# A change to a kernel

A Trainium2 kernel in Tile for eight cores. Each change is traced through the code before it is run; then its result is given, and at the end why.

## The inputs

From the reference program:

~~~python
D_MODEL = 1024
BATCH = 1
SEQ = 512
DEPTH = 1
SSM_EXPAND = 2
SSM_D_INNER = SSM_EXPAND * D_MODEL
SSM_HEAD_DIM = 64
SSM_N_HEADS = SSM_D_INNER // SSM_HEAD_DIM
SSM_N_GROUPS = 8
SSM_D_STATE = 128
SSM_CHUNK = 128
SSM_CONV_DIM = SSM_D_INNER + 2 * SSM_N_GROUPS * SSM_D_STATE
GDN_HEAD_K = 128
GDN_HEAD_V = 128
GDN_N_QK_HEADS = D_MODEL // GDN_HEAD_K
GDN_N_V_HEADS = 2 * GDN_N_QK_HEADS
GDN_KEY_DIM = GDN_N_QK_HEADS * GDN_HEAD_K
GDN_VAL_DIM = GDN_N_V_HEADS * GDN_HEAD_V
GDN_CHUNK = 64
GDN_CONV_DIM = 2 * GDN_KEY_DIM + GDN_VAL_DIM
CONV_K = 4
MLP_HIDDEN = 4 * D_MODEL
EPS = 1e-6
IN_SPLIT_SIZES = (SSM_D_INNER, SSM_CONV_DIM, SSM_N_HEADS, GDN_CONV_DIM, GDN_VAL_DIM,
                  GDN_N_V_HEADS, GDN_N_V_HEADS, D_MODEL, D_MODEL)
IN_PROJ_DIM = sum(IN_SPLIT_SIZES)
kernel_name = "hybrid_ssd_gdn_sandwich_adaln_block"
_first_inputs = setup_float32
_narrow_inputs = setup_float32
~~~

The reference program's inputs, by name, type and shape, before any split over the cores:

~~~text
x: bfloat16 [1, 512, 1024]
c: bfloat16 [1, 1024]
w_ada: bfloat16 [1, 1024, 6144]
b_ada: bfloat16 [1, 6144]
norm_mix_pre: bfloat16 [1, 1024]
norm_mix_post: bfloat16 [1, 1024]
w_in: bfloat16 [1, 1024, 14400]
ssm_conv_w: bfloat16 [1, 4, 4096]
ssm_conv_b: bfloat16 [1, 4096]
ssm_dt_bias: bfloat16 [1, 32]
ssm_A_log: bfloat16 [1, 32]
ssm_D: bfloat16 [1, 32]
ssm_norm_w: bfloat16 [1, 2048]
gdn_conv_w: bfloat16 [1, 4, 4096]
gdn_dt_bias: bfloat16 [1, 16]
gdn_A_log: bfloat16 [1, 16]
gdn_norm_w: bfloat16 [1, 128]
w_ssm_up: bfloat16 [1, 2048, 1024]
w_gdn_up: bfloat16 [1, 2048, 1024]
w_out: bfloat16 [1, 1024, 1024]
norm_mlp_pre: bfloat16 [1, 1024]
norm_mlp_post: bfloat16 [1, 1024]
w_mlp_up: bfloat16 [1, 1024, 4096]
w_mlp_down: bfloat16 [1, 4096, 1024]
~~~

## The kernel

This version passes the check below.

~~~python
import numpy as np
import ml_dtypes
import concourse.bass as bass
from concourse import mybir
BF = mybir.dt.bfloat16
F32 = mybir.dt.float32
U8 = mybir.dt.uint8
ACT = mybir.ActivationFunctionType
ALU = mybir.AluOpType
GROUPS = [list(range(8))]
EPS = 1e-6
S8 = ("core_a", "core_b", "hbm")
O_Z, O_X, O_B, O_C, O_DT = 0, 2048, 4096, 5120, 6144
O_Q, O_K, O_V, O_ZG, O_BG, O_AG, O_GS, O_GG = 6176, 7200, 8224, 10272, 12320, 12336, 12352, 13376
def input_shard_spec():
    return {
        "ssm_dt_bias": (None, S8), "ssm_A_log": (None, S8), "ssm_D": (None, S8),
        "gdn_dt_bias": (None, S8), "gdn_A_log": (None, S8), "ssm_norm_w": (None, S8),
        "w_mlp_up": (None, None, S8), "w_mlp_down": (None, S8, None),
    }
def _consts():
    i = np.arange(128)
    k, s = i[:, None], i[None, :]
    ident = (k == s)
    upper = (k <= s)
    lower = (k > s)
    ones = np.ones((128, 128))
    nstrict = -(k > s).astype(np.float32)
    em = np.zeros((128, 4, 2, 128))
    for r in range(8):
        for a in range(16):
            for t in range(4):
                for h in range(2):
                    em[r * 16 + a, t, h, h * 64 + t * 16 + a] = 1
    cb = np.concatenate([m.astype(np.float32) for m in (ident, upper, lower, ones, nstrict)] + [em.reshape(128, 1024)], 1)
    msk = np.zeros((128, 14, 128), np.uint8)
    for l in range(7):
        b = 1 << l
        m = ((k // b) % 2 == 1) & (s // b == k // b - 1)
        msk[:, 2 * l] = m
        msk[:, 2 * l + 1] = m.T
    pair = ((k % 64) == (s % 64)).astype(np.float32)
    half = np.zeros((128, 2, 128), np.float32)
    half[:, 0, :64] = 1
    half[:, 1, 64:] = 1
    cf = np.concatenate([ident.astype(np.float32), pair, half.reshape(128, 256)], 1).astype(np.float32)
    return cb.astype(ml_dtypes.bfloat16), msk.reshape(128, 14 * 128), cf
def kernel(tc, ins, outs):
    nc = tc.nc
    V, A, P, T = nc.vector, nc.scalar, nc.gpsimd, nc.tensor
    PW = nc.gpsimd
    out = outs[0]
    cb_np, msk_np, cf_np = _consts()
    cb_d = nc.inline_tensor(cb_np, name="cst_bf")
    mk_d = nc.inline_tensor(msk_np, name="cst_u8")
    cf_d = nc.inline_tensor(cf_np, name="cst_f32")
    pidg = nc.gpsimd.partition_id()
    with tc.sbuf_pool(name="ar", bufs=1) as AR, tc.sbuf_pool(name="w", bufs=1) as W, tc.sbuf_pool(name="sm", bufs=2) as SM, \
            tc.psum_pool(name="pa", bufs=3) as PA, tc.psum_pool(name="pb", bufs=3) as PB, tc.psum_pool(name="pc", bufs=2) as PC:
        S0 = 68 * 1024 + 256
        def at(off_kb, shape, dt, name):
            return AR.tile(shape, dt, name=name, offset=int(off_kb * 1024))
        def sat(off_kb, shape, dt, name):
            return AR.tile(shape, dt, name=name, offset=S0 + int(off_kb * 1024))
        def psa(dt=F32, n=512):
            return PA.tile([128, n], dt, name="psa", tag="psa")
        def psc(dt=F32, n=512):
            return PC.tile([128, n], dt, name="psc", tag="psc")
        def psb(dt=F32, n=512):
            return PB.tile([128, n], dt, name="psb", tag="psb")
        ctiny = W.tile([128, 8], F32, name="ctiny")
        V.memset(ctiny[:, 0:1], EPS)
        V.memset(ctiny[:, 1:2], 1.0)
        V.memset(ctiny[:, 2:6], -0.5)
        V.memset(ctiny[:, 6:7], EPS * EPS * 128)
        c_eps, c_one, c_mh, c_ee = ctiny[:, 0:1], ctiny[:, 1:2], ctiny[:, 2:6], ctiny[:, 6:7]
        xt = [at(12 + 2 * t, [128, 1024], BF, f"xt{t}") for t in range(4)]
        def x_load(t):
            nc.sync.dma_start(out=xt[t][:], in_=ins["x"][0, t * 128:(t + 1) * 128, :])
        cT = W.tile([128, 8], BF, name="cT")
        nc.sync.dma_start(out=cT[:], in_=ins["c"][0].rearrange("(k p) -> p k", p=128))
        x_load(0)
        pid = nc.sync.partition_id()
        wada = at(0, [128, 8, 3, 256], BF, "wada")
        bT = W.tile([128, 3, 2], BF, name="bT")
        mpre = W.tile([128, 8], BF, name="mpre")
        cb = W.tile([128, cb_np.shape[1]], BF, name="cb")
        pida = nc.scalar.partition_id()
        def ada_load(j):
            nc.sync.dma_start(out=wada[:, :, j, :],
                              in_=ins["w_ada"][0][:, bass.ds(pid * 256 + j * 2048, 256)].rearrange("(k p) c -> p k c", p=128))
        def bada_load(j):
            nc.scalar.dma_start(out=bT[:, j, :], in_=ins["b_ada"][0, bass.ds(pida * 256 + j * 2048, 256)].rearrange("(h p) -> p h", p=128))
        bada_load(0)
        A.preload_act_table_set("natural_log_exp_and_others")
        ada_load(0)
        x_load(1)
        nc.sync.dma_start(out=cb[:, 0:640], in_=cb_d[:, 0:640])
        x_load(2)
        x_load(3)
        nc.sync.dma_start(out=mpre[:], in_=ins["norm_mix_pre"][0].rearrange("(k p) -> p k", p=128))
        cf = W.tile([128, cf_np.shape[1]], F32, name="cf")
        ident, upper, lower, ones, nstrict = [cb[:, i * 128:(i + 1) * 128] for i in range(5)]
        em = cb[:, 640:1664].rearrange("p (i h m) -> p i h m", i=4, h=2)
        identf, pair = cf[:, 0:128], cf[:, 128:256]
        half = cf[:, 256:512].rearrange("p (h m) -> p h m", h=2)
        crow = W.tile([128, 128], BF, name="crow")
        rows = W.tile([128, 128], BF, name="rows")
        V.memset(crow[:], 0.0)
        P.memset(rows[:], 0.0)
        R_SCW, R_GCW, R_SCB = 0, 16, 32
        R_MPOST, R_LPRE, R_LPOST, R_SNW, R_GNW = 0, 8, 16, 24, 26
        scw, gcw = ins["ssm_conv_w"][0], ins["gdn_conv_w"][0]
        def two(src, n):
            return src.rearrange("t (b c) -> t b c", b=2)[:, :, bass.ds(pidg * n, n)]
        for r, n, src in (
                (R_GCW, 8, two(gcw[:, 0:2048], 128)),
                (R_GCW + 8, 8, gcw[:, bass.ds(pidg * 256 + 2048, 256)].rearrange("t (b c) -> t b c", b=2)),
                (R_SCW, 8, scw[:, bass.ds(pidg * 256, 256)].rearrange("t (b c) -> t b c", b=2)),
                (R_SCW + 8, 8, two(scw[:, 2048:4096], 128)),
                (R_SCB, 2, ins["ssm_conv_b"][0:1, bass.ds(pidg * 256, 256)].rearrange("o (a c) -> (o a) c", c=128)),
                (R_SCB + 2, 2, two(ins["ssm_conv_b"][0:1, 2048:4096], 128))):
            nc.gpsimd.dma_start(out=crow[r:r + n, :], in_=src)
        def conv_row(ti):
            return (R_SCW if ti < 4 else R_GCW) + ((ti % 4) // 2) * 8 + ti % 2
        vec = W.tile([128, 16], BF, name="vec")
        for off, n, nm in ((0, 2, "gdn_dt_bias"), (2, 4, "ssm_dt_bias"), (6, 2, "gdn_A_log"), (8, 4, "ssm_A_log")):
            nc.sync.dma_start(out=vec[:, off:off + n], in_=ins[nm][0:1, :].broadcast_to([128, n]))
        win = ins["w_in"][0]
        def wload(name, n, off, o):
            t = at(o, [128, 8, n], BF, name)
            nc.sync.dma_start(out=t[:], in_=win[:, bass.ds(pid * n + off, n)].rearrange("(k p) c -> p k c", p=128))
            return t
        wsm = at(20, [128, 8, 8], BF, "wsm")
        for o, n, off in ((0, 2, O_AG), (2, 4, O_DT), (6, 2, O_BG)):
            nc.sync.dma_start(out=wsm[:, :, o:o + n], in_=win[:, bass.ds(pid * n + off, n)].rearrange("(k p) c -> p k c", p=128))
        wk = wload("wk", 128, O_K, 20.25)
        wq = wload("wq", 128, O_Q, 22.25)
        wv = wload("wv", 256, O_V, 24.25)
        mk = W.tile([128, 14, 128], U8, name="mk")
        nc.sync.dma_start(out=mk[:], in_=mk_d[:, :].rearrange("p (a b) -> p a b", a=14))
        wB = wload("wB", 128, O_B, 28.25)
        wC = wload("wC", 128, O_C, 30.25)
        wx = wload("wx", 256, O_X, 32.25)
        nc.sync.dma_start(out=vec[:, 12:16], in_=ins["ssm_D"][0:1, :].broadcast_to([128, 4]))
        wz = wload("wz", 256, O_Z, 48)
        wzg = wload("wzg", 256, O_ZG, 52)
        ada_load(1)
        ada_load(2)
        wgs = wload("wgs", 128, O_GS, 56)
        wgg = wload("wgg", 128, O_GG, 58)
        nc.sync.dma_start(out=cb[:, 640:1664], in_=cb_d[:, 640:1664])
        nc.sync.dma_start(out=cf[:], in_=cf_d[:, :])
        xo = sat(22, [64, 1024], BF, "xo")
        nc.sync.dma_start(out=xo[:], in_=ins["x"][0, bass.ds(pid * 64, 64), :])
        for r, n, src in (
                (R_GNW, 1, ins["gdn_norm_w"][0:1, :]),
                (R_SNW, 2, ins["ssm_norm_w"][0].rearrange("(a c) -> a c", c=128)),
                (R_MPOST, 8, ins["norm_mix_post"][0].rearrange("(a c) -> a c", c=128)),
                (R_LPRE, 8, ins["norm_mlp_pre"][0].rearrange("(a c) -> a c", c=128)),
                (R_LPOST, 8, ins["norm_mlp_post"][0].rearrange("(a c) -> a c", c=128))):
            nc.sync.dma_start(out=rows[r:r + n, :], in_=src)
        wguB = W.tile([128, 8, 1024], BF, name="wguB")
        wguA = at(0, [128, 8, 1024], BF, "wguA")
        def wgu_load(t, q):
            for hf in range(2):
                nc.sync.dma_start(out=t[:, hf * 4:hf * 4 + 4, :], in_=ins["w_gdn_up"][0, q * 1024 + hf * 512:q * 1024 + hf * 512 + 512, :].rearrange("(k p) c -> p k c", p=128))
        wgu_load(wguB, 1)
        wguk = [wguA[:, k, :] for k in range(8)] + [wguB[:, k, :] for k in range(8)]
        def exchange(dst, src, stream=None, **kw):
            with tc.collective(replica_groups=GROUPS, shared_outs=[dst], sems=1, stream=stream) as cc:
                (recv,) = cc.sems
                inc = cc.remote_dma_broadcast_einops(dst, src, remote_sem=recv, **kw)
                cc.wait_inc(recv, inc, acquire=[dst])
        with tc.manual_schedule(engines={mybir.EngineType.PE, mybir.EngineType.Activation, mybir.EngineType.DVE, mybir.EngineType.Pool}):
            cs = SM.tile([128, 8], F32, name="cs")
            A.activation(cs[:], cT[:], ACT.Exp, scale=-1.0)
            V.tensor_scalar_add(cs[:], cs[:], 1.0)
            V.reciprocal(cs[:], cs[:])
            cact = SM.tile([128, 8], BF, name="cact")
            V.tensor_mul(cact[:], cs[:], cT[:])
            def mod_part(j0, n, name):
                ps = psb(F32, 8)
                for j in range(j0, j0 + n):
                    for hf in range(2):
                        c_ = (j - j0) * 2 + hf
                        for k in range(8):
                            T.matmul(ps[:, c_:c_ + 1], wada[:, k, j, hf * 128:hf * 128 + 128], cact[:, k:k + 1], start=k == 0, stop=k == 7)
                loc = W.tile([128, 2 * n], F32, name=name + "l")
                V.tensor_add(loc[:], ps[:, 0:2 * n], bT[:, j0:j0 + n, :].rearrange("p j h -> p (j h)"))
                full = W.tile([128, 8, 2 * n], F32, name=name)
                exchange(full[:], loc[:], repeat="R p f -> S p R f")
                return full
            hT = at(60, [128, 8, 512], BF, "hT")
            tps = [(psa if k < 2 else psc)(BF, 1024) for k in range(4)]
            xss = [SM.tile([128, 1], F32, name=f"ss{t}") for t in range(4)]
            xrs = [SM.tile([128, 1], F32, name=f"rs{t}") for t in range(4)]
            def x_sq(t):
                junk = sat(6 + 2 * t, [128, 1024], BF, f"junk{t}")
                if t % 2 == 0:
                    A.activation(junk[:], xt[t][:], ACT.Square, scale=1.0 / 32, accum_out=xss[t][:])
                else:
                    V.scalar_tensor_tensor(junk[:], xt[t][:], 1.0 / 1024, xt[t][:], ALU.mult, ALU.mult, accum_out=xss[t][:])
            def x_rs(t):
                A.activation(xrs[t][:], xss[t][:], ACT.Ln, bias=c_eps)
                A.activation(xrs[t][:], xrs[t][:], ACT.Exp, scale=-0.5)
            def x_tr(t):
                xn = sat(2 + 2 * (t % 2), [128, 1024], BF, f"xn{t}")
                V.tensor_scalar_mul(xn[:], xt[t][:], xrs[t][:])
                for k in range(8):
                    T.transpose(tps[k // 2][:, (k % 2) * 512 + t * 128:(k % 2) * 512 + t * 128 + 128], xn[:, k * 128:(k + 1) * 128], ident)
            modA = mod_part(0, 1, "modA")
            hps = psb()
            def heat(n):
                for _ in range(n):
                    T.matmul(hps[:], ident, cb[:, 0:512], start=True, stop=True)
            x_sq(0)
            x_rs(0)
            x_tr(0)
            heat(4)
            x_sq(1)
            x_rs(1)
            x_sq(2)
            x_tr(1)
            heat(1)
            x_sq(3)
            x_rs(2)
            x_tr(2)
            x_rs(3)
            x_tr(3)
            heat(3)
            def bc(ap, n):
                return ap.unsqueeze(1).broadcast_to([128, n, ap.shape[-1]])
            eA = SM.tile([128, 6], F32, name="eA")
            A.activation(eA[:], vec[:, 6:12], ACT.Exp)
            sh1 = W.tile([128, 8], F32, name="sh1")
            S1 = W.tile([128, 8], F32, name="S1")
            V.scalar_tensor_tensor(S1[:], modA[:, 4:8, :].rearrange("p r h -> p (r h)"), 1.0, mpre[:], ALU.add, ALU.mult)
            V.tensor_copy(sh1[:], modA[:, 0:4, :].rearrange("p r h -> p (r h)"))
            def evict(k, act):
                src = tps[k // 2][:, (k % 2) * 512:(k % 2) * 512 + 512]
                if act:
                    A.activation(hT[:, k, :], src, ACT.Identity, bias=sh1[:, k:k + 1], scale=S1[:, k:k + 1])
                else:
                    V.tensor_scalar(hT[:, k, :], src, S1[:, k:k + 1], sh1[:, k:k + 1], ALU.mult, ALU.add)
            for k in (0, 1, 4):
                evict(k, True)
            for k in (2, 3, 6, 7, 5):
                evict(k, False)
            cr_ps = psb(BF, 128)
            T.transpose(cr_ps[:], crow[:], ident)
            cprm = W.tile([128, 128], BF, name="cprm")
            V.tensor_copy(cprm[:], cr_ps[:])
            cpb = W.tile([128, 4], F32, name="cpb")
            V.tensor_copy(cpb[:], cr_ps[:, R_SCB:R_SCB + 4])
            dg = at(36.25, [128, 8, 4, 128], BF, "dg")
            def mk_dg(ti, eng):
                r = conv_row(ti)
                cw = cprm[:, r:r + 8].rearrange("p (j b) -> p j b", b=2)[:, :, 0:1].broadcast_to([128, 4, 128])
                eng.tensor_tensor(dg[:, ti], bc(ident, 4), cw, ALU.mult)
            mk_dg(5, V)
            mk_dg(4, V)
            TT = sat(14, [128, 4, 2, 128], BF, "TT")
            RR = sat(16, [128, 4, 2, 128], BF, "RR")
            for g in range(2):
                V.tensor_copy(TT[:, 2 * g:2 * g + 2].rearrange("p c h l -> p (c h) l"), bc(ident, 4))
                V.tensor_copy(RR[:, 2 * g:2 * g + 2].rearrange("p c h l -> p (c h) l"), bc(ident, 4))
            def proj(wt, off):
                ps = psa()
                for i, k in enumerate((0, 2, 3, 1, 6, 7, 4, 5)):
                    T.matmul(ps[:], wt[:, k, off:off + 128], hT[:, k, :], start=i == 0, stop=i == 7)
                return ps
            coff = {"kT": 18, "qT": 19, "vT0": 20, "vT1": 21, "kn": 22, "qn": 23, "BT": 28, "CT": 29, "xT0": 30, "xT1": 31}
            def conv_in(ps, ti):
                ci = SM.tile([128, 516], BF, name="ci", bufs=3)
                V.memset(ci[:, 0:4], 0.0)
                if ti >= 4:
                    V.tensor_copy(ci[:, 4:516], ps[:])
                else:
                    A.copy(ci[:, 4:516], ps[:])
                return ci
            def conv_mm(ci, ti, name):
                p2 = psa()
                for j in range(4):
                    T.matmul(p2[:], dg[:, ti, j, :], ci[:, j + 1:j + 513], start=j == 0, stop=j == 3)
                return p2
            def conv_out(p2, ti, name):
                o = sat(coff[name], [128, 512], BF, name)
                if ti < 4:
                    A.activation(o[:], p2[:], ACT.Silu, bias=cpb[:, ti:ti + 1])
                else:
                    A.activation(o[:], p2[:], ACT.Silu)
                return o
            def conv(wt, off, ti, name):
                return conv_out(conv_mm(conv_in(proj(wt, off), ti), ti, name), ti, name)
            pk = proj(wk, 0)
            sps = psb()
            for c in range(4):
                for k in range(8):
                    T.matmul(sps[:, c * 8:c * 8 + 8], hT[:, k, c * 128:(c + 1) * 128], wsm[:, k, :], start=k == 0, stop=k == 7)
            pq = proj(wq, 0)
            sv = sps[:, 0:32].rearrange("p (c e) -> p c e", e=8)
            raw = SM.tile([128, 4, 6], F32, name="raw")
            V.tensor_tensor(raw[:], sv[:, :, 0:6], bc(vec[:, 0:6], 4), ALU.add)
            ax = SM.tile([128, 4, 6], F32, name="ax")
            V.scalar_tensor_tensor(ax[:], raw[:], -1.0, raw[:], ALU.mult, ALU.max)
            A.activation(ax[:], ax[:], ACT.Exp, scale=-1.0)
            A.activation(ax[:], ax[:], ACT.Ln, bias=c_one)
            sp = W.tile([128, 4, 6], F32, name="sp")
            V.scalar_tensor_tensor(sp[:], raw[:], 0.0, ax[:], ALU.max, ALU.add)
            av = W.tile([128, 4, 6], F32, name="av")
            V.scalar_tensor_tensor(av[:], sp[:], -1.0, bc(eA[:], 4), ALU.mult, ALU.mult)
            beta = W.tile([128, 4, 2], F32, name="beta")
            A.activation(beta[:], sv[:, :, 6:8], ACT.Exp, scale=-1.0)
            V.tensor_scalar_add(beta[:], beta[:], 1.0)
            V.reciprocal(beta[:], beta[:])
            avb = W.tile([128, 24], BF, name="avb")
            V.tensor_copy(avb[:, 0:8].rearrange("p (c h) -> p c h", h=2), av[:, :, 0:2])
            V.tensor_copy(avb[:, 8:24].rearrange("p (c h) -> p c h", h=4), av[:, :, 2:6])
            wps = psb()
            T.matmul(wps[:, 0:24], lower, avb[:], start=True, stop=True)
            T.matmul(wps[:, 24:48], upper, avb[:], start=True, stop=True)
            wsE = W.tile([128, 48], F32, name="wsE")
            A.activation(wsE[:], wps[:, 0:48], ACT.Exp)
            wsG, wsS = wsE[:, 0:8].rearrange("p (c h) -> p c h", h=2), wsE[:, 8:24].rearrange("p (c h) -> p c h", h=4)
            ecG = wsE[:, 24:32].rearrange("p (c h) -> p c h", h=2)
            ck = conv_in(pk, 5)
            DTg = sat(40, [128, 4, 2, 128], BF, "DTg")
            EBg = sat(42, [128, 4, 2, 128], BF, "EBg")
            DTs = sat(44, [128, 4, 4, 128], BF, "DTs")
            EBs = sat(48, [128, 4, 4, 128], BF, "EBs")
            DN = sat(0, [128, 4, 2, 128], BF, "DN")
            def masked(eng, t, mask, lo):
                eng.tensor_tensor(t[:], bc(mask, 8), avb[:, lo:lo + 8].unsqueeze(2).broadcast_to([128, 8, 128]), ALU.mult)
                return t
            def decay(dst, st, src, q, pool=psb):
                d = pool()
                T.matmul(d[:], st, src[:, q * 4:q * 4 + 4, :].rearrange("p a l -> p (a l)"), start=True, stop=True)
                A.activation(dst, d[:], ACT.Exp)
            fl = lambda t, c, n: t[:, c:c + n].rearrange("p c h l -> p (c h l)")
            aU = masked(V, sat(32, [128, 8, 128], BF, "aU"), upper, 0)
            aL = masked(P, sat(34, [128, 8, 128], BF, "aL"), lower, 0)
            mk_dg(6, P)
            mk_dg(7, P)
            p2k = conv_mm(ck, 5, "kT")
            cq = conv_in(pq, 4)
            p2q = conv_mm(cq, 4, "qT")
            pv0 = proj(wv, 0)
            kT = conv_out(p2k, 5, "kT")
            qT = conv_out(p2q, 4, "qT")
            def tok_sumsq(src, name):
                sq = SM.tile([128, 512], BF, name="sq")
                V.tensor_mul(sq[:], src[:], src[:])
                ps = psb(F32, 4)
                for c in range(4):
                    T.matmul(ps[:, c:c + 1], sq[:, c * 128:(c + 1) * 128], ones[:, 0:1], start=True, stop=True)
                o = W.tile([128, 4], F32, name=name)
                V.tensor_scalar_add(o[:], ps[:], EPS)
                return o
            ksq = tok_sumsq(kT, "ksq")
            rk2 = W.tile([128, 4], F32, name="rk2")
            V.reciprocal(rk2[:], ksq[:])
            rk1 = W.tile([128, 4], F32, name="rk1")
            P.tensor_tensor(rk1[:], ksq[:], c_mh, ALU.pow)
            def e2(ap):
                return ap.unsqueeze(2).broadcast_to([128, 4, 2])
            bk2 = W.tile([128, 4, 2], F32, name="bk2")
            V.tensor_tensor(bk2[:], beta[:], e2(rk2[:]), ALU.mult)
            NA = sat(2, [128, 4, 2, 128], BF, "NA")
            AT = sat(4, [128, 4, 2, 128], BF, "AT")
            QE = sat(6, [128, 4, 2, 128], BF, "QE")
            VB = sat(8, [128, 4, 2, 128], BF, "VB")
            KBE = sat(10, [128, 4, 2, 128], BF, "KBE")
            KD = sat(12, [128, 4, 2, 128], BF, "KD")
            def b2(ap, n=2):
                return ap.unsqueeze(1).broadcast_to([128, n, 128])
            def dmm(st, src, q, pool):
                d = pool()
                T.matmul(d[:], st, src[:, q * 4:q * 4 + 4, :].rearrange("p a l -> p (a l)"), start=True, stop=True)
                return d
            dN = [dmm(upper, aL, q, psb) for q in range(2)]
            for q in range(2):
                A.activation(fl(DN, 2 * q, 2), dN[q][:], ACT.Exp)
            kk = psc()
            for c in range(4):
                T.matmul(kk[:, c * 128:(c + 1) * 128], kT[:, c * 128:(c + 1) * 128], kT[:, c * 128:(c + 1) * 128], start=True, stop=True)
            kkm = SM.tile([128, 4, 128], BF, name="kkm", bufs=1)
            V.tensor_tensor(kkm[:], kk[:].rearrange("p (c l) -> p c l", c=4), bc(nstrict, 4), ALU.mult)
            for c in range(4):
                for h in range(2):
                    V.scalar_tensor_tensor(NA[:, c, h, :], DN[:, c, h, :], bk2[:, c, h:h + 1], kkm[:, c, :], ALU.mult, ALU.mult)
            qk = psc()
            for c in range(4):
                T.matmul(qk[:, c * 128:(c + 1) * 128], kT[:, c * 128:(c + 1) * 128], qT[:, c * 128:(c + 1) * 128], start=True, stop=True)
            for q in range(2):
                decay(fl(DTg, 2 * q, 2), lower, aU, q)
            for q in range(2):
                decay(fl(EBg, 2 * q, 2), ones, aU, q)
            qkm = sat(36, [128, 4, 128], BF, "qkm")
            V.tensor_tensor(qkm[:], qk[:].rearrange("p (c l) -> p c l", c=4), bc(upper, 4), ALU.mult)
            be2 = W.tile([128, 4, 2], F32, name="be2")
            P.tensor_tensor(be2[:], bk2[:], ecG, ALU.mult)
            bv = W.tile([128, 4, 2], F32, name="bv")
            P.tensor_tensor(bv[:], beta[:], e2(rk1[:]), ALU.mult)
            Dc = W.tile([128, 2], F32, name="Dc")
            for i in range(2):
                for hh in range(2):
                    P.tensor_copy(Dc[hh * 64:hh * 64 + 64, i:i + 1], vec[hh * 64:hh * 64 + 64, 12 + 2 * i + hh:13 + 2 * i + hh])
        aUs = [masked(P, sat(28 + 2 * i, [128, 8, 128], BF, f"aUs{i}"), upper, 8 + 8 * i) for i in range(2)]
        for ti in (2, 3, 0, 1):
            mk_dg(ti, P)
        for j in (1, 2):
            bada_load(j)
        modB = mod_part(1, 2, "modB")
        wgu_load(wguA, 0)
        wup = W.tile([128, 8, 512], BF, name="wup")
        nc.sync.dma_start(out=wup[:], in_=ins["w_mlp_up"][0].rearrange("(k p) c -> p k c", p=128))
        prob = lambda t, g: t[:, 2 * g:2 * g + 2].rearrange("p c h l -> p (c h) l")
        for l in range(7):
            for g in range(2):
                n_, t_, r_ = prob(NA, g), prob(TT, g), prob(RR, g)
                p1 = psb()
                p1v = p1[:].rearrange("p (a l) -> p a l", a=4)
                if l == 0:
                    V.copy_predicated(t_, b2(mk[:, 0, :], 4), n_)
                    for q in range(4):
                        T.matmul(p1v[:, q, :], n_[:, q, :], ident, start=True, stop=True)
                    V.copy_predicated(r_, b2(mk[:, 1, :], 4), p1v)
                    continue
                for q in range(4):
                    T.matmul(p1v[:, q, :], n_[:, q, :], r_[:, q, :], start=True, stop=True)
                pp = SM.tile([128, 4, 128], BF, name="pp")
                A.activation(pp[:], p1v, ACT.Copy)
                p2 = psb()
                p2v = p2[:].rearrange("p (a l) -> p a l", a=4)
                for q in range(4):
                    T.matmul(p2v[:, q, :], t_[:, q, :], pp[:, q, :], start=True, stop=True)
                if l < 6:
                    p3 = psb()
                    p3v = p3[:].rearrange("p (a l) -> p a l", a=4)
                    for q in range(4):
                        T.matmul(p3v[:, q, :], pp[:, q, :], t_[:, q, :], start=True, stop=True)
                V.copy_predicated(r_, b2(mk[:, 2 * l + 1, :], 4), p2v)
                if l < 6:
                    V.copy_predicated(t_, b2(mk[:, 2 * l, :], 4), p3v)
        qsq = tok_sumsq(qT, "qsq")
        V.tensor_scalar_mul(qsq[:], qsq[:], EPS * 128)
        with tc.manual_schedule(engines={mybir.EngineType.Activation}):
            for c in range(4):
                decay(fl(DTs, c, 1), lower, aUs[c // 2], c % 2, psc)
                decay(fl(EBs, c, 1), ones, aUs[c // 2], c % 2, psc)
            pv1 = proj(wv, 128)
            vT = [conv_out(conv_mm(conv_in(pv0, 6), 6, "vT0"), 6, "vT0")]
            vT.append(conv_out(conv_mm(conv_in(pv1, 7), 7, "vT1"), 7, "vT1"))
        for c in range(4):
            sl = slice(c * 128, (c + 1) * 128)
            V.tensor_tensor(AT[:, c], DTg[:, c], b2(qkm[:, c, :]), ALU.mult)
            tp = psc(BF, 384)
            T.transpose(tp[:, 0:128], kT[:, sl], ident)
            T.transpose(tp[:, 128:256], vT[0][:, sl], ident)
            T.transpose(tp[:, 256:384], vT[1][:, sl], ident)
            for h in range(2):
                if c > 0:
                    A.activation(KBE[:, c, h, :], tp[:, 0:128], ACT.Copy, scale=be2[:, c, h:h + 1])
                if c < 3:
                    A.activation(KD[:, c, h, :], tp[:, 0:128], ACT.Copy, scale=wsG[:, c, h:h + 1])
                A.activation(VB[:, c, h, :], tp[:, 128 + h * 128:256 + h * 128], ACT.Copy, scale=bv[:, c, h:h + 1])
        for c in range(1, 4):
            P.tensor_tensor(QE[:, c], EBg[:, c], b2(qT[:, c * 128:(c + 1) * 128]), ALU.mult)
        ST = [[W.tile([128, 128], BF, name=f"ST{h}_{i}") for i in range(2)] for h in range(2)]
        oT = [sat(24 + h, [128, 512], BF, f"oT{h}") for h in range(2)]
        for c in range(4):
            for h in range(2):
                if c > 0:
                    wp = psb(F32, 128)
                    T.matmul(wp[:], KBE[:, c, h, :], RR[:, c, h, :], start=True, stop=True)
                    wT = SM.tile([128, 128], BF, name="wT")
                    A.mul(wT[:], wp[:], -1.0)
                vp = psb(F32, 128)
                T.matmul(vp[:], RR[:, c, h, :], VB[:, c, h, :], start=True, stop=c == 0)
                if c > 0:
                    T.matmul(vp[:], wT[:], ST[h][c % 2][:], start=False, stop=True)
                vn = SM.tile([128, 128], BF, name="vn")
                V.tensor_copy(vn[:], vp[:])
                op = psb(F32, 128)
                if c > 0:
                    T.matmul(op[:], ST[h][c % 2][:], QE[:, c, h, :], start=True, stop=False)
                T.matmul(op[:], vn[:], AT[:, c, h, :], start=c == 0, stop=True)
                A.copy(oT[h][:, c * 128:(c + 1) * 128], op[:])
                if c < 3:
                    sp_ = psb(F32, 128)
                    T.matmul(sp_[:], KD[:, c, h, :], vn[:], start=True, stop=True)
                    nxt = ST[h][(c + 1) % 2]
                    if c == 0:
                        V.tensor_copy(nxt[:], sp_[:])
                    else:
                        V.scalar_tensor_tensor(nxt[:], ST[h][c % 2][:], EBg[:, c, h, 127:128], sp_[:], ALU.mult, ALU.add)
        pr_ps = psb(BF, 128)
        T.transpose(pr_ps[:], rows[:], ident)
        prm = W.tile([128, 128], F32, name="prm")
        V.tensor_copy(prm[:], pr_ps[:])
        BT = conv(wB, 0, 2, "BT")
        CT = conv(wC, 0, 3, "CT")
        xT = [conv(wx, 128 * i, i, f"xT{i}") for i in range(2)]
        yT = [sat(34 + i, [128, 512], BF, f"yT{i}") for i in range(2)]
        Sst = [W.tile([128, 4, 64], BF, name=f"Sst{i}") for i in range(2)]
        def ssd_chunk(c):
            sl = slice(c * 128, (c + 1) * 128)
            cps = psc(F32, 128)
            T.matmul(cps[:], BT[:, sl], CT[:, sl], start=True, stop=True)
            cbm = SM.tile([128, 128], BF, name="cbm")
            V.tensor_mul(cbm[:], cps[:], upper)
            MM = SM.tile([128, 4, 128], BF, name="MM")
            V.tensor_tensor(MM[:], DTs[:, c], b2(cbm[:], 4), ALU.mult)
            tp = psc(BF, 384)
            T.transpose(tp[:, 0:128], xT[0][:, sl], ident)
            T.transpose(tp[:, 128:256], xT[1][:, sl], ident)
            T.transpose(tp[:, 256:384], BT[:, sl], ident)
            xd = SM.tile([128, 4, 64], BF, name="xd")
            V.tensor_tensor(xd[:], tp[:, 0:256].rearrange("p (h q) -> p h q", h=4),
                            sp[:, c, 2:6].unsqueeze(2).broadcast_to([128, 4, 64]), ALU.mult)
            if c < 3:
                xw = SM.tile([128, 4, 64], BF, name="xw")
                V.tensor_tensor(xw[:], xd[:], wsS[:, c, :].unsqueeze(2).broadcast_to([128, 4, 64]), ALU.mult)
                Bs = SM.tile([128, 128], BF, name="Bs")
                A.copy(Bs[:], tp[:, 256:384])
            if c > 0:
                CE = SM.tile([128, 4, 128], BF, name="CE")
                P.tensor_tensor(CE[:], EBs[:, c], b2(CT[:, sl], 4), ALU.mult)
            for i in range(2):
                yp = psc(F32, 128)
                for hh in range(2):
                    h = 2 * i + hh
                    o = yp[hh * 64:hh * 64 + 64, :]
                    T.matmul(o, xd[:, h, :], MM[:, h, :], start=True, stop=c == 0)
                    if c > 0:
                        T.matmul(o, Sst[c % 2][:, h, :], CE[:, h, :], start=False, stop=True)
                V.scalar_tensor_tensor(yT[i][:, sl], xT[i][:, sl], Dc[:, i:i + 1], yp[:], ALU.mult, ALU.add)
            if c < 3:
                sps_ = psc(F32, 256)
                T.matmul(sps_[:], Bs[:], xw[:].rearrange("p h q -> p (h q)"), start=True, stop=True)
                nxt = Sst[(c + 1) % 2]
                pv = sps_[:].rearrange("p (h q) -> p h q", h=4)
                if c == 0:
                    A.copy(nxt[:], pv)
                else:
                    V.tensor_tensor(nxt[:], Sst[c % 2][:], EBs[:, c, :, 127:128].broadcast_to([128, 4, 64]), ALU.mult)
                    V.tensor_tensor(nxt[:], nxt[:], pv, ALU.add)
        def silu_proj(wt, dst, o):
            for i in range(2):
                ps = proj(wt, 128 * i)
                t = sat(o + i, [128, 512], BF, f"{dst}{i}")
                A.activation(t[:], ps[:], ACT.Silu)
                yield t
        gy = W.tile([128, 8, 4, 64], BF, name="gy")
        ygs = gy[:, :, 0:2, :]
        gyd = W.tile([128, 8, 4, 64], BF, name="gyd")
        ygd, gdst = gyd[:, :, 0:2, :], gyd[:, :, 2:4, :]
        v8 = lambda ap: ap.rearrange("p (s t) -> p s t", s=8)
        ssd_chunk(0)
        zg = list(silu_proj(wzg, "zg", 26))
        zws, gsq = [], []
        for h in range(2):
            zw = SM.tile([128, 512], BF, name="zw")
            V.tensor_scalar_mul(zw[:], zg[h][:], prm[:, R_GNW:R_GNW + 1])
            V.tensor_mul(zw[:], zw[:], oT[h][:])
            zws.append(zw)
            sq = SM.tile([128, 512], BF, name="sq")
            V.tensor_mul(sq[:], oT[h][:], oT[h][:])
            gsq.append(sq)
        ssd_chunk(1)
        for h in range(2):
            ps = psb(F32, 4)
            for c in range(4):
                T.matmul(ps[:, c:c + 1], gsq[h][:, c * 128:(c + 1) * 128], ones[:, 0:1], start=True, stop=True)
            t = SM.tile([128, 4], F32, name="nt")
            V.scalar_tensor_tensor(t[:], ps[:], 1.0 / 128, qsq[:], ALU.mult, ALU.add)
            P.tensor_tensor(t[:], t[:], c_mh, ALU.pow)
            rb = psb()
            for c in range(4):
                dd = SM.tile([128, 128], BF, name="dd")
                A.mul(dd[:], ident, t[:, c:c + 1])
                T.matmul(rb[:, c * 128:(c + 1) * 128], ones, dd[:], start=True, stop=True)
            V.tensor_tensor(ygs[:, :, h, :], v8(zws[h][:]), v8(rb[:]), ALU.mult)
        ssd_chunk(2)
        ssd_chunk(3)
        for i, w_ in enumerate((wgs, wgg)):
            ps = proj(w_, 0)
            th = sat(38 + i, [128, 512], BF, f"th{i}")
            A.activation(th[:], ps[:], ACT.Tanh, scale=0.5)
            V.tensor_scalar(gy[:, :, 2 + i, :], th[:].rearrange("p (s t) -> p s t", s=8), 0.5, 0.5, ALU.mult, ALU.add)
        exchange(gyd[:].rearrange("p r a t -> p r (a t)"), gy[:].rearrange("p r a t -> p r (a t)"), stream="g", rearrange="R p S f -> S p R f")
        def col_rstd(parts, scale, bias, o, name):
            ps = psb()
            for i, p_ in enumerate(parts):
                T.matmul(ps[:], ones, p_, start=i == 0, stop=i == len(parts) - 1)
            A.activation(ps[:], ps[:], ACT.Ln, bias=bias, scale=scale)
            rb = sat(o, [128, 512], BF, name)
            A.activation(rb[:], ps[:], ACT.Exp, scale=-0.5)
            return rb
        with tc.manual_schedule(engines={mybir.EngineType.Activation}):
            zs = list(silu_proj(wz, "zs", 32))
            A.preload_act_table_set("natural_log_exp_and_others")
        wsuq = [at(16 + 8 * q, [128, 4, 1024], BF, f"wsu{q}") for q in range(4)]
        wo = sat(0, [128, 8, 1024], BF, "wo")
        for hf in range(2):
            nc.sync.dma_start(out=wo[:, hf * 4:hf * 4 + 4, :], in_=ins["w_out"][0, hf * 512:hf * 512 + 512, :].rearrange("(k p) c -> p k c", p=128))
        def wsu_load(q):
            nc.sync.dma_start(out=wsuq[q][:], in_=ins["w_ssm_up"][0, q * 512:(q + 1) * 512, :].rearrange("(k p) c -> p k c", p=128))
        wsuk = [wsuq[k // 4][:, k % 4, :] for k in range(16)]
        wsu_load(0)
        wsu_load(1)
        wsu_load(2)
        wsu_load(3)
        v42 = lambda ap: ap.rearrange("p (r h) -> p r h", h=2)
        G1 = W.tile([128, 8], F32, name="G1")
        V.tensor_tensor(v42(G1[:]), modB[:, 0:4, 0:2], v42(prm[:, R_MPOST:R_MPOST + 8]), ALU.mult)
        sh2 = W.tile([128, 8], F32, name="sh2")
        V.tensor_copy(v42(sh2[:]), modB[:, 4:8, 0:2])
        S2 = W.tile([128, 8], F32, name="S2")
        V.scalar_tensor_tensor(v42(S2[:]), modB[:, 0:4, 2:4], 1.0, v42(prm[:, R_LPRE:R_LPRE + 8]), ALU.add, ALU.mult)
        G2 = W.tile([128, 8], F32, name="G2")
        V.tensor_tensor(v42(G2[:]), modB[:, 4:8, 2:4], v42(prm[:, R_LPOST:R_LPOST + 8]), ALU.mult)
        yss = W.tile([128, 8, 2, 64], BF, name="yss")
        yz = []
        sqs = []
        for i in range(2):
            t = sat(36 + i, [128, 512], BF, f"yz{i}")
            V.tensor_mul(t[:], yT[i][:], zs[i][:])
            yz.append(t)
            s = sat(38 + i, [128, 512], BF, f"ysq{i}")
            V.tensor_mul(s[:], t[:], t[:])
            sqs.append(s)
        for i in range(2):
            V.tensor_scalar_mul(yz[i][:], yz[i][:], prm[:, R_SNW + i:R_SNW + i + 1])
        rb = col_rstd([s[:] for s in sqs], 1.0 / 256, c_eps, 44, "srb")
        for i in range(2):
            V.tensor_tensor(yss[:, :, i, :], v8(yz[i][:]), v8(rb[:]), ALU.mult)
        ysd = W.tile([128, 8, 2, 64], BF, name="ysd")
        exchange(ysd[:].rearrange("p r a t -> p r (a t)"), yss[:].rearrange("p r a t -> p r (a t)"), stream="s", rearrange="R p S f -> S p R f")
        def upproj(wt, src):
            ps = psa()
            for d in range(8):
                for k in range(16):
                    T.matmul(ps[:, d * 64:(d + 1) * 64], wt[k][:, d * 128:(d + 1) * 128], src[:, k // 2, k % 2, :], start=k == 0, stop=k == 15)
            return ps
        xoT = W.tile([128, 8, 64], F32, name="xoT")
        xp = psa(BF, 512)
        for k in range(8):
            T.transpose(xp[:, k * 64:(k + 1) * 64], xo[:, k * 128:(k + 1) * 128], ident[0:64, 0:64])
        A.copy(xoT[:].rearrange("p k t -> p (k t)"), xp[:])
        def up_half(wt, src, q):
            ps = psa(F32, 256)
            for d in range(4):
                for k in range(16):
                    T.matmul(ps[:, d * 64:(d + 1) * 64], wt[k][:, (4 * q + d) * 128:(4 * q + d + 1) * 128], src[:, k // 2, k % 2, :], start=k == 0, stop=k == 15)
            return ps[:].rearrange("p (d t) -> p d t", d=4)
        mg = at(64, [128, 8, 64], F32, "mg")
        ms = at(66, [128, 8, 64], F32, "ms")
        mT = W.tile([128, 8, 64], BF, name="mT")
        qs = [slice(4 * q, 4 * q + 4) for q in range(2)]
        for q in range(2):
            V.tensor_tensor(mg[:, qs[q]], up_half(wguk, ygd, q), gdst[:, qs[q], 1, :], ALU.mult)
        for q in range(2):
            V.tensor_tensor(ms[:, qs[q]], up_half(wsuk, ysd, q), gdst[:, qs[q], 0, :], ALU.mult)
            V.tensor_add(mT[:, qs[q]], mg[:, qs[q]], ms[:, qs[q]])
        opv = []
        for q in range(2):
            ps = psa(F32, 256)
            for d in range(4):
                for k in range(8):
                    T.matmul(ps[:, d * 64:(d + 1) * 64], wo[:, k, (4 * q + d) * 128:(4 * q + d + 1) * 128], mT[:, k, :], start=k == 0, stop=k == 7)
            opv.append(ps[:].rearrange("p (d t) -> p d t", d=4))
        wdn = at(16, [128, 4, 1024], BF, "wdn")
        nc.sync.dma_start(out=wdn[:], in_=ins["w_mlp_down"][0].rearrange("(k p) c -> p k c", p=128))
        b64 = lambda ap: ap.unsqueeze(2).broadcast_to([128, 4, 64])
        bt4 = lambda ap: ap.unsqueeze(1).broadcast_to([128, 4, 64])
        def rms64(sqv, dt, name):
            ps = psb(F32, 64)
            for k in range(8):
                T.matmul(ps[:], ones, sqv[:, k, :], start=k == 0, stop=k == 7)
            A.activation(ps[:], ps[:], ACT.Ln, bias=c_eps, scale=1.0 / 1024)
            r = SM.tile([128, 64], dt, name=name)
            A.activation(r[:], ps[:], ACT.Exp, scale=-0.5)
            return r
        sq1 = SM.tile([128, 8, 64], BF, name="sq1")
        og = SM.tile([128, 8, 64], F32, name="og", bufs=1)
        for q in range(2):
            A.activation(sq1[:, qs[q]], opv[q], ACT.Square)
            V.tensor_tensor(og[:, qs[q]], opv[q], b64(G1[:, qs[q]]), ALU.mult)
        r1 = rms64(sq1, F32, "r1")
        x1 = W.tile([128, 8, 64], F32, name="x1")
        sq2 = SM.tile([128, 8, 64], BF, name="sq1")
        for q in range(2):
            V.tensor_tensor(og[:, qs[q]], og[:, qs[q]], bt4(r1[:]), ALU.mult)
            V.tensor_add(x1[:, qs[q]], og[:, qs[q]], xoT[:, qs[q]])
            A.activation(sq2[:, qs[q]], x1[:, qs[q]], ACT.Square)
        xs2 = SM.tile([128, 8, 64], F32, name="og", bufs=1)
        for q in range(2):
            V.tensor_tensor(xs2[:, qs[q]], x1[:, qs[q]], b64(S2[:, qs[q]]), ALU.mult)
        r2 = rms64(sq2, F32, "r1")
        h2 = W.tile([128, 8, 64], BF, name="h2")
        h2a = [sat(16 + 4 * q, [128, 8, 4, 64], BF, f"h2a{q}") for q in range(2)]
        for q in range(2):
            ks = slice(4 * q, 4 * q + 4)
            V.tensor_tensor(xs2[:, ks], xs2[:, ks], r2[:].unsqueeze(1).broadcast_to([128, 4, 64]), ALU.mult)
            V.tensor_tensor(h2[:, ks], xs2[:, ks], sh2[:, ks].unsqueeze(2).broadcast_to([128, 4, 64]), ALU.add)
            exchange(h2a[q][:].rearrange("p r k t -> p r (k t)"), h2[:, ks].rearrange("p k t -> p (k t)"), stream="gs"[q], repeat="R p f -> S p R f")
        dgk = sat(40, [128, 8, 128], F32, "dgk")
        P.tensor_tensor(dgk[:], bc(identf, 8), G2[:].unsqueeze(2).broadcast_to([128, 8, 128]), ALU.mult)
        g2p = psa()
        for k in range(4):
            for hh in range(2):
                T.matmul(g2p[:, k * 128:(k + 1) * 128], half[:, hh, :], dgk[:, hh * 4 + k, :], start=hh == 0, stop=hh == 1)
        g2r = W.tile([128, 512], F32, name="g2r")
        A.copy(g2r[:], g2p[:])
        hps = psb()
        for _ in range(4):
            T.matmul(hps[:], h2[:, 0:2, :].rearrange("p k t -> p (k t)"), wdn[:, 0, 0:512], start=True, stop=True)
        hid = [sat(48 + m, [128, 512], BF, f"hid{m}") for m in range(4)]
        ups = [psa(), psa(), psa(), psb()]
        for q in range(2):
            for m in range(4):
                for k in range(4):
                    T.matmul(ups[m][:], wup[:, 4 * q + k, m * 128:(m + 1) * 128], h2a[q][:, :, k, :], start=q + k == 0, stop=q + k == 4)
        for m in range(4):
            ps = ups[m]
            rl = SM.tile([128, 512], BF, name="sq")
            A.activation(rl[:].rearrange("p (i s a) -> p s i a", i=4, s=8), ps[:].rearrange("p (s i a) -> p s i a", s=8, i=4), ACT.Relu)
            V.tensor_mul(hid[m][:], rl[:], rl[:])
        x1p = psb()
        for k in range(4):
            for hh in range(2):
                T.matmul(x1p[hh * 64:hh * 64 + 64, k * 128:(k + 1) * 128], x1[:, hh * 4 + k, :], identf, start=True, stop=True)
        x1r = W.tile([128, 512], F32, name="x1r")
        A.copy(x1r[:], x1p[:])
        dsrc = sat(24, [128, 4, 1024], BF, "dsrc")
        ddst = [sat(32 + 4 * q, [128, 2, 1024], BF, f"ddst{q}") for q in range(2)]
        fp = psb()
        for i in range(4):
            for n in range(2):
                ps = psa()
                for m in range(4):
                    lt = hid[m][:, i * 128:(i + 1) * 128]
                    T.matmul(ps[:], lt, wdn[:, m, n * 512:(n + 1) * 512], start=m == 0, stop=m == 3)
                if n == 0:
                    A.copy(dsrc[:, i, 0:512], ps[:])
                else:
                    V.tensor_copy(dsrc[:, i, 512:1024], ps[:])
            if i % 2:
                exchange(ddst[i // 2][:].rearrange("p i d -> p (i d)"), dsrc[:, i - 1:i + 1, :].rearrange("p i d -> p (i d)"), stream="gs"[i // 2], rearrange="R (S a) f -> S (R a) f")
        hp2 = psb()
        for _ in range(9):
            T.matmul(hp2[:], dsrc[:, 3, 896:1024], wdn[:, 0, 0:512], start=True, stop=True)
        for i in range(4):
            for hh in range(2):
                T.matmul(fp[:], em[:, i, hh, :], ddst[i // 2][:, i % 2, hh * 512:(hh + 1) * 512], start=i + hh == 0, stop=i + hh == 4)
        junk2 = SM.tile([128, 512], BF, name="sq")
        fs = SM.tile([128, 1], F32, name="fs")
        A.activation(junk2[:], fp[:], ACT.Square, accum_out=fs[:])
        fg = SM.tile([128, 8, 64], F32, name="og", bufs=1)[:].rearrange("p a b -> p (a b)")
        V.tensor_tensor(fg, fp[:], g2r[:], ALU.mult)
        f2 = psb(F32, 1)
        T.matmul(f2[:], pair, fs[:], start=True, stop=True)
        fr = SM.tile([128, 1], F32, name="fr")
        A.activation(fr[:], f2[:], ACT.Ln, bias=c_eps, scale=1.0 / 1024)
        A.activation(fr[:], fr[:], ACT.Exp, scale=-0.5)
        fo = W.tile([128, 512], BF, name="fo")
        fa = [sat(40 + 4 * q, [128, 8, 256], BF, f"fa{q}") for q in range(2)]
        ov = out[0].rearrange("(r t) (h f) -> h t r f", r=8, h=2)
        for q in range(2):
            cs_ = slice(256 * q, 256 * q + 256)
            V.scalar_tensor_tensor(fo[:, cs_], fg[:, cs_], fr[:], x1r[:, cs_], ALU.mult, ALU.add)
            exchange(fa[q][:], fo[:, cs_], stream="gs"[q], repeat="R p f -> S p R f")
        for q in range(2):
            cs_ = slice(256 * q, 256 * q + 256)
            nc.sync.dma_start(out=ov[0][:, :, cs_], in_=fa[q][0:64])
            nc.scalar.dma_start(out=ov[1][:, :, cs_], in_=fa[q][64:128])
~~~

## The check

Each version is built for the chip and then run in the instruction-level simulator with its race detector on. The run must end, and the outputs must be finite and agree with the reference within bounds. A version can fail by a data race, a semaphore race, a deadlock, NaN or inf, wrong values, a read of memory that it has not written, or a refusal by the build. The simulator fills memory that was never written with NaN and refuses most reads of bytes that still belong to an earlier tile. Tile gives a tile its slot at its first write; tiles of one tag take their slots in the order in which the code first writes them, while other ready work may be reordered; a deadlock over slots is found when the kernel is built.

## Change 1, to the kernel above

~~~diff
--- before.py
+++ after.py
@@ -2,6 +2,7 @@
 import ml_dtypes
 import concourse.bass as bass
 from concourse import mybir
+from concourse.libnrt import PhysicalAddress, get_dma_mask_from_physical, physical_to_logical_core_id
 BF = mybir.dt.bfloat16
 F32 = mybir.dt.float32
 U8 = mybir.dt.uint8
@@ -717,6 +718,8 @@
         hps = psb()
         for _ in range(4):
             T.matmul(hps[:], h2[:, 0:2, :].rearrange("p k t -> p (k t)"), wdn[:, 0, 0:512], start=True, stop=True)
+        fa = sat(40, [128, 8, 512], BF, "fa")
+        P.memset(fa[:], 0.0)
         hid = [sat(48 + m, [128, 512], BF, f"hid{m}") for m in range(4)]
         ups = [psa(), psa(), psa(), psb()]
         for q in range(2):
@@ -766,13 +769,22 @@
         A.activation(fr[:], f2[:], ACT.Ln, bias=c_eps, scale=1.0 / 1024)
         A.activation(fr[:], fr[:], ACT.Exp, scale=-0.5)
         fo = W.tile([128, 512], BF, name="fo")
-        fa = [sat(40 + 4 * q, [128, 8, 256], BF, f"fa{q}") for q in range(2)]
+        V.scalar_tensor_tensor(fo[:], fg, fr[:], x1r[:], ALU.mult, ALU.add)
+        phys_of = {physical_to_logical_core_id(k, 0): k for k in range(128)}
+        with tc.collective(replica_groups=GROUPS, shared_outs=[fa[:]], sems=1, stream="g") as cc:
+            (recv,) = cc.sems
+            for arm in tc.SwitchCoreId([mybir.EngineType.Pool], n=128):
+                base = arm.logical - arm.logical % 8
+                root = phys_of[base]
+                if arm.logical == base:
+                    inc = sum(bin(get_dma_mask_from_physical(phys_of[base + r], root)).count("1") for r in range(1, 8))
+                    cc.wait_entry_barrier(synchronizes=[fa[:]])
+                    cc.wait_inc(recv, inc, acquire=[fa[:]])
+                else:
+                    to = PhysicalAddress.from_phys(root)
+                    cc.remote_dma(fa[:, arm.logical % 8, :], fo[:], remote_sem=recv, pid=to.pnc, routing_id=to.rid,
+                                  dma_engine_mask=get_dma_mask_from_physical(arm.pa.phys, root))
         ov = out[0].rearrange("(r t) (h f) -> h t r f", r=8, h=2)
-        for q in range(2):
-            cs_ = slice(256 * q, 256 * q + 256)
-            V.scalar_tensor_tensor(fo[:, cs_], fg[:, cs_], fr[:], x1r[:, cs_], ALU.mult, ALU.add)
-            exchange(fa[q][:], fo[:, cs_], stream="gs"[q], repeat="R p f -> S p R f")
-        for q in range(2):
-            cs_ = slice(256 * q, 256 * q + 256)
-            nc.sync.dma_start(out=ov[0][:, :, cs_], in_=fa[q][0:64])
-            nc.scalar.dma_start(out=ov[1][:, :, cs_], in_=fa[q][64:128])
+        for h, eng in ((0, nc.sync), (1, nc.scalar)):
+            eng.dma_start(out=ov[h][:, 0], in_=fo[h * 64:h * 64 + 64, :])
+            eng.dma_start(out=ov[h][:, 1:8], in_=fa[h * 64:h * 64 + 64, 1:8, :])
~~~

### Trace

1. The hunks, in order.
 - Import hunk: three names from `concourse.libnrt`. No memory is touched.
 - Hunk after the second `hps` loop: `fa = sat(40, [128, 8, 512] BF)`, 8 KiB per partition at S0+40..48 KiB, and `P.memset(fa[:], 0.0)`.
 - Tail hunk, first part: the two half-width `fa[q]` tiles and their two broadcasts go. One full-width write of `fo` replaces two half writes.
 - Tail hunk, second part: one collective on stream `"g"` with one semaphore `recv`, and a Pool switch of 128 arms. A root arm waits; other arms send `fo` to `fa[:, arm.logical % 8, :]` on the root.
 - Tail hunk, third part: four output DMAs replace four, with `ov[h][:, 0]` from `fo` and `ov[h][:, 1:8]` from `fa`.

2. Address of `fa`. The size is 8·512·2 = 8192 bytes, so S0+40..48 KiB. The two old tiles were 8·256·2 = 4096 bytes each at 40 and 44, the same range, so the arena does not grow. Neighbours still live: `dsrc` 24..32, `ddst` 32..40, `hid` 48..52. None overlaps.

3. Does the early memset trample a live tile? `dgk = sat(40, ...)` is 8·128·4 = 4096 bytes, 40..44. Its last readers are the `g2p` matmuls, printed before the memset. `srb` at 44, and the older `DTg`, `EBg`, `DTs`, have their last reads also earlier. `fa` takes its range at the memset, after those readers, and Tile orders that write behind them. The writer of `dgk` is also on Pool, and the wait needed is on PE: `g2p` needs only `half`, `dgk` and a `psa` slot, none of which depends on `fa`. There is no cycle. The memset is a bf16 SBUF write, legal on Pool.

4. `V.scalar_tensor_tensor(fo[:], fg, fr[:], x1r[:], ...)`. `fg` is already the flattened [128, 512] view, `fo` and `x1r` are [128, 512], and `fr` is [128, 1]. All are in SBUF and start at partition 0. It computes what the two halves computed. Legal, with equal values.

5. Trips of the switch, group 0..7.
 - logical 0: `base` = 0, equal to `arm.logical`. It waits on the entry barrier, then on `recv` reaching `inc`, the sum of mask bit counts for r = 1..7.
 - logical 1: sends to `fa[:, 1, :]` of the root.
 - logical 4: sends to slot 4.
 - logical 7: sends to slot 7.
 Arms 8..127 have bases 8, 16, ..., 120 and belong to cores outside `GROUPS`. Seven senders fill slots 1..7 on core 0. Nobody sends to any other core.

6. Is `inc` met? The sender's mask is `get_dma_mask_from_physical(arm.pa.phys, root)`, and the root counts bits of `get_dma_mask_from_physical(phys_of[base + r], root)`. Where `phys_of` inverts the arm's mapping, the two agree engine for engine. The Trainium skill's DMA page says that each participating engine posts a +1 after its data, but that an ordinary HWDGE or SWDGE DMA totals 16. For `remote_dma` with an explicit mask the printed lines do not give the total. A mismatch would hang the root or let it pass early. No printed line contradicts one +1 per masked engine, so this stays a risk, not a finding.

7. Can a remote write to `fa` land before the root's memset? The memset is a tracked write of `fa`, and `shared_outs=[fa[:]]` ties the collective's entry to that tile. The senders' arm has no explicit entry wait, but `exchange` also issues its remote DMA without one, inside the same context. Whether plain `remote_dma` includes that wait lies in the builder and is left out. The root's arm, which sends nothing, calls `cc.wait_entry_barrier(synchronizes=[fa[:]])` itself, consistent with a wait that sending otherwise includes. No race is shown.

8. Reads after the collective. On the root, `fa[..., 1:8, :]` is read by the sync and scalar DMAs after `cc.wait_inc(recv, inc, acquire=[fa[:]])`, which puts `fa` behind the arrival. On cores 1..7 the read is of memset zeros: written memory, so neither NaN nor an unwritten read. `fo` is read by the outgoing DMA and the output DMA and is not rewritten. `"g"` was last used for `ddst[0]`, a completed wait before `fp` could be formed.

9. Output shapes. `ov[h]` is [64 t, 8 r, 512 f]. `ov[h][:, 0]` is [64, 512] against `fo[h*64:h*64+64, :]`, and `ov[h][:, 1:8]` is [64, 7, 512] against `fa[h*64:h*64+64, 1:8, :]`. They match. Both halves h are written, so every element of `out` is written once.

10. What values reach `out`? Core r holds tokens r·64..r·64+63: `xo` is loaded from `bass.ds(pid * 64, 64)`, and `fo` inherits that.
 - Core 0: block 0 is its own `fo`, and blocks 1..7 are the senders' `fo`. The output is complete and correct.
 - Core 1: block 0 of `out` receives core 1's tokens 64..127, which belong in block 1. Blocks 1..7 receive zeros.
 - Core 7: block 0 receives tokens 448..511, and the rest is zeros.
 Before the change, `repeat="R p f -> S p R f"` delivered all eight blocks to every core, so each core's `out` was the whole answer.

11. Does any printed line make cores 1..7's `out` irrelevant? `input_shard_spec` names inputs only, and nothing declares an output owned by core 0. The deliberate `P.memset` keeps the seven other outputs finite, which fits an author who expects only the root's tensor to be compared. Which cores are compared is not printed. The check asks that the outputs agree with the reference, and seven of eight do not.

12. Weighing. Addresses, shapes, operand legality and the ordering of `fa` hold. The mask count and the sender's entry wait are hidden in the builder and show no contradiction. The certain effect, on every schedule, is seven cores with a misplaced block and 448 rows of zeros. That is finite and wrong wherever it is compared. The forecast is wrong values; the doubt is that only core 0 may be read, in which case the riskiest access is the remote write into `fa`, closed by the root's `wait_inc`.

Verdict before the run: it gives wrong values (chance of passing: 42 in 100).

### Result

The version passed the check.

## Why change 1 passed

A near version read memory that it had not written, or went out of bounds:

~~~text
concourse.bass_interp.WorkerFailure: Worker process crashed during simulation: 2 (exit code 1), 3 (exit code 1), 4 (exit code 1), 5 (exit code 1), 6 (exit code 1), 7 (exit code 1), 8 (exit code 1)
Worker 2 raised RuntimeError: Attempt to read data for sbuf tensor fa_1990 (id: 247) accessed memory that's potentially conflicting with
- DTs_418 (line 65, id: 74)
- srb_1405 (line 65, id: 211)
- dgk_1819 (line 65, 
~~~

From that version to this one:

~~~diff
--- before.py
+++ after.py
@@ -3,5 +3,5 @@
 import concourse.bass as bass
 from concourse import mybir
-from concourse.libnrt import PhysicalAddress, get_dma_mask_from_physical
+from concourse.libnrt import PhysicalAddress, get_dma_mask_from_physical, physical_to_logical_core_id
 BF = mybir.dt.bfloat16
 F32 = mybir.dt.float32
@@ -719,4 +719,6 @@
         for _ in range(4):
             T.matmul(hps[:], h2[:, 0:2, :].rearrange("p k t -> p (k t)"), wdn[:, 0, 0:512], start=True, stop=True)
+        fa = sat(40, [128, 8, 512], BF, "fa")
+        P.memset(fa[:], 0.0)
         hid = [sat(48 + m, [128, 512], BF, f"hid{m}") for m in range(4)]
         ups = [psa(), psa(), psa(), psb()]
@@ -769,6 +771,5 @@
         fo = W.tile([128, 512], BF, name="fo")
         V.scalar_tensor_tensor(fo[:], fg, fr[:], x1r[:], ALU.mult, ALU.add)
-        fa = sat(40, [128, 8, 512], BF, "fa")
-        phys_of = {PhysicalAddress.from_phys(k).to_logical(): k for k in range(128)}
+        phys_of = {physical_to_logical_core_id(k, 0): k for k in range(128)}
         with tc.collective(replica_groups=GROUPS, shared_outs=[fa[:]], sems=1, stream="g") as cc:
             (recv,) = cc.sems
~~~

It most easily breaks at `eng.dma_start(out=ov[h][:, 1:8], in_=fa[h * 64:h * 64 + 64, 1:8, :])`, which all eight cores run although only the root is sent anything. On the other seven, the sole writer of `fa` is `P.memset(fa[:], 0.0)`. The near version allocated `fa` at the tail with no memset. Its message says a read of `fa_1990` hit bytes conflicting with `DTs`, `srb` and `dgk`, earlier tiles at S0+40..48 KiB, and it lists workers 2 to 8 but not 1. Likely worker 1 is the root. Rule, from the check and the message: for most reads, these output DMAs' included, the bytes must be written under the read's own tile.

The root's reads are ordered by `cc.wait_inc(recv, inc, acquire=[fa[:]])`. That line only announces a count; readers after the join wait for the largest count over the arms, and the join pads arms that announced less, so the other cores' output DMAs do not hang. The root's memset stays clear of arriving data; opening the collective with `shared_outs=[fa[:]]`, after the memset in the code, is likely what does that. `inc` evidently matched the arrivals.

Those seven cores still write a misplaced block and zeros into their own `out`. Passing implies their `out` is not compared, likely only the root's is. A chip run is not run.

The trace in hindsight. Steps 11 and 12 went wrong. Step 11 granted "Which cores are compared is not printed", then counted "seven of eight do not" agree, and step 12 forecast wrong values from it; the effect that step 12 called "certain" is real, but it is not what the check compares. It was assumed that every core's `out` is compared. The printed code pointed the other way: a root arm is chosen deliberately, all traffic goes to it, and `P.memset(fa[:], 0.0)` serves only the cores that receive nothing. Step 10's values are right.

Step 5's "It waits on the entry barrier, then on `recv`" reads `cc.wait_inc` as executing a wait; it only announces a count. Step 8 therefore never asked how the output DMAs after the join on cores 1 to 7 get past a count that only the root's arm announces; padding at the join answers it. Step 8 did correctly see the memset as what makes their read legal. Step 12's "closed by the root's `wait_inc`" covers only the root's later accesses of `fa`; that line does not order the arriving write after the memset. Step 6's mask risk and step 7's entry race did not appear in the passing run.

To carry over. When a broadcast becomes a gather to one root, check that every core still running the final read has written that buffer, and settle whose output is compared before calling the other cores' values a failure.
